# A change to a kernel

A Trainium2 kernel in Tile. Each change is traced through the code before it is run; then its result is given, and at the end why.

## The reference

~~~python
import math
import jax, jax.numpy as jnp
from jax import lax
import numpy as np
D_MODEL = 1024
BATCH = 1
SEQ = 2048
DEPTH = 1
PLE_DIM = 256
ROPE_THETA = 10000.0
RMS_EPS = 1e-6
Q_BLOCK = 128
D_MIX = D_MODEL
DIFF_WIDTH = D_MIX // 2
DIFF_HEADS = 4
DIFF_HD = DIFF_WIDTH // (2 * DIFF_HEADS)
MLA_WIDTH = D_MIX - DIFF_WIDTH
MLA_HEADS = 8
MLA_NOPE = 64
MLA_ROPE = 32
MLA_V = MLA_WIDTH // MLA_HEADS
MLA_Q_LORA = 384
MLA_KV_LORA = 128
SPLIT_SIZES = (DIFF_WIDTH, DIFF_WIDTH, DIFF_WIDTH, DIFF_WIDTH,
               MLA_Q_LORA, MLA_KV_LORA, MLA_ROPE, MLA_WIDTH)
D_IN = sum(SPLIT_SIZES)
kernel_name = "hymba_diffattn_mla_parallel_heads"
def rms_norm(x, g):
    xf = x.astype(jnp.float32)
    y = xf * lax.rsqrt(jnp.mean(xf * xf, axis=-1, keepdims=True) + RMS_EPS)
    return (y * g.astype(jnp.float32)).astype(x.dtype)
def rope(x, pos):
    d = x.shape[-1]
    inv = ROPE_THETA ** (-jnp.arange(0, d, 2, dtype=jnp.float32) / d)
    ang = pos.astype(jnp.float32)[..., None] * inv
    cos = jnp.cos(ang)[:, :, None, :]
    sin = jnp.sin(ang)[:, :, None, :]
    xf = x.astype(jnp.float32)
    x1, x2 = xf[..., : d // 2], xf[..., d // 2:]
    return jnp.concatenate([x1 * cos - x2 * sin, x2 * cos + x1 * sin], axis=-1).astype(x.dtype)
def to_blocks(t):
    b, s = t.shape[:2]
    return t.reshape(b, s // Q_BLOCK, Q_BLOCK, *t.shape[2:]).swapaxes(0, 1)
def from_blocks(t):
    nb, b, blk = t.shape[:3]
    return t.swapaxes(0, 1).reshape(b, nb * blk, *t.shape[3:])
def causal_probs(scores, start, seq):
    q_idx = start + jnp.arange(Q_BLOCK)
    k_idx = jnp.arange(seq)
    mask = k_idx[None, :] <= q_idx[:, None]
    return jax.nn.softmax(jnp.where(mask, scores, -jnp.inf), axis=-1)
def diff_attention(q, k, v, lam, pos):
    b, s, h, _, d = q.shape
    q = rope(q.reshape(b, s, 2 * h, d), pos).reshape(b, s, h, 2, d)
    k = rope(k.reshape(b, s, 2 * h, d), pos).reshape(b, s, h, 2, d)
    scale = d ** -0.5
    def block(args):
        qb, start = args
        sc = jnp.einsum('bqhmd,bkhmd->mbhqk', qb, k).astype(jnp.float32) * scale
        pr = causal_probs(sc, start, s)
        a = pr[0] - lam * pr[1]
        return jnp.einsum('bhqk,bkhe->bqhe', a.astype(v.dtype), v)
    starts = jnp.arange(s // Q_BLOCK) * Q_BLOCK
    return from_blocks(lax.map(block, (to_blocks(q), starts)))
def mla_attention(q_nope, q_rope, k_nope, k_rope, v):
    s = q_nope.shape[1]
    scale = (MLA_NOPE + MLA_ROPE) ** -0.5
    def block(args):
        qn, qr, start = args
        sc = (jnp.einsum('bqhd,bkhd->bhqk', qn, k_nope)
              + jnp.einsum('bqhr,bkr->bhqk', qr, k_rope)).astype(jnp.float32) * scale
        pr = causal_probs(sc, start, s)
        return jnp.einsum('bhqk,bkhd->bqhd', pr.astype(v.dtype), v)
    starts = jnp.arange(s // Q_BLOCK) * Q_BLOCK
    return from_blocks(lax.map(block, (to_blocks(q_nope), to_blocks(q_rope), starts)))
def setup_inputs(seed: int = 0) -> dict:
    key = jax.random.key(seed)
    ks = jax.random.split(key, 16)
    nrm = jax.random.normal
    f32 = jnp.float32
    x = nrm(ks[0], (BATCH, SEQ, D_MODEL), f32)
    p = nrm(ks[1], (DEPTH, BATCH, SEQ, PLE_DIM), f32)
    offset = jax.random.randint(ks[2], (BATCH, 1), 0, 1024, dtype=jnp.int32)
    positions = (offset + jnp.arange(SEQ, dtype=jnp.int32)[None, :]).astype(jnp.int32)
    norm_g = 1.0 + 0.02 * nrm(ks[3], (DEPTH, D_MODEL), f32)
    w_in = nrm(ks[4], (DEPTH, D_MODEL, D_IN), f32) * D_MODEL ** -0.5
    diff_lambda = 0.1 * nrm(ks[5], (DEPTH, 4, DIFF_HD), f32)
    diff_subln_g = 1.0 + 0.02 * nrm(ks[6], (DEPTH, 2 * DIFF_HD), f32)
    mla_q_norm_g = 1.0 + 0.02 * nrm(ks[7], (DEPTH, MLA_Q_LORA), f32)
    w_uq = nrm(ks[8], (DEPTH, MLA_Q_LORA, MLA_HEADS * (MLA_NOPE + MLA_ROPE)), f32) * MLA_Q_LORA ** -0.5
    mla_kv_norm_g = 1.0 + 0.02 * nrm(ks[9], (DEPTH, MLA_KV_LORA), f32)
    w_ukv = nrm(ks[10], (DEPTH, MLA_KV_LORA, MLA_HEADS * (MLA_NOPE + MLA_V)), f32) * MLA_KV_LORA ** -0.5
    w_out = nrm(ks[11], (DEPTH, D_MIX, D_MODEL), f32) * D_MIX ** -0.5
    w_ple = nrm(ks[12], (DEPTH, PLE_DIM, D_MODEL), f32) * PLE_DIM ** -0.5
    w_ple_gate = nrm(ks[13], (DEPTH, D_MODEL, D_MODEL), f32) * D_MODEL ** -0.5
    final_norm_g = 1.0 + 0.02 * nrm(ks[14], (D_MODEL,), f32)
    return {"x": x, "p": p, "positions": positions, "norm_g": norm_g, "w_in": w_in,
            "diff_lambda": diff_lambda, "diff_subln_g": diff_subln_g,
            "mla_q_norm_g": mla_q_norm_g, "w_uq": w_uq, "mla_kv_norm_g": mla_kv_norm_g,
            "w_ukv": w_ukv, "w_out": w_out, "w_ple": w_ple, "w_ple_gate": w_ple_gate,
            "final_norm_g": final_norm_g}
def reference(x, p, positions, norm_g, w_in, diff_lambda, diff_subln_g, mla_q_norm_g, w_uq,
              mla_kv_norm_g, w_ukv, w_out, w_ple, w_ple_gate, final_norm_g):
    b, s, _ = x.shape
    offsets = [int(o) for o in np.cumsum(SPLIT_SIZES)[:-1]]
    h = x
    for i in range(DEPTH):
        n = rms_norm(h, norm_g[i])
        proj = n @ w_in[i]
        dq, dk, dv, dgate, cq, ckv, kr, mgate = jnp.split(proj, offsets, axis=-1)
        lq1, lk1, lq2, lk2 = diff_lambda[i].astype(jnp.float32)
        lam_init = 0.8 - 0.6 * math.exp(-0.3 * i)
        lam = jnp.exp(jnp.sum(lq1 * lk1)) - jnp.exp(jnp.sum(lq2 * lk2)) + lam_init
        od = diff_attention(dq.reshape(b, s, DIFF_HEADS, 2, DIFF_HD),
                            dk.reshape(b, s, DIFF_HEADS, 2, DIFF_HD),
                            dv.reshape(b, s, DIFF_HEADS, 2 * DIFF_HD), lam, positions)
        od = rms_norm(od, diff_subln_g[i]) * (1.0 - lam_init)
        od = od.reshape(b, s, DIFF_WIDTH) * jax.nn.silu(dgate)
        q = (rms_norm(cq, mla_q_norm_g[i]) @ w_uq[i]).reshape(b, s, MLA_HEADS, MLA_NOPE + MLA_ROPE)
        q_nope = q[..., :MLA_NOPE]
        q_rope = rope(q[..., MLA_NOPE:], positions)
        kv = (rms_norm(ckv, mla_kv_norm_g[i]) @ w_ukv[i]).reshape(b, s, MLA_HEADS, MLA_NOPE + MLA_V)
        k_nope, v = kv[..., :MLA_NOPE], kv[..., MLA_NOPE:]
        k_rope = rope(kr[:, :, None, :], positions)[:, :, 0, :]
        om = mla_attention(q_nope, q_rope, k_nope, k_rope, v).reshape(b, s, MLA_WIDTH)
        om = om * jax.nn.silu(mgate)
        h = h + jnp.concatenate([od, om], axis=-1) @ w_out[i]
        h = h + (p[i] @ w_ple[i]) * jax.nn.sigmoid(h @ w_ple_gate[i])
    return rms_norm(h, final_norm_g)
_drawn_inputs = setup_inputs
def setup_inputs(seed=0):
    import zlib
    import numpy as np
    out = dict(_drawn_inputs(seed))
    spreads = {}
    factors = {'norm_g': 4.945,
     'diff_lambda': 3.1,
     'diff_subln_g': 8.0,
     'mla_q_norm_g': 8.0,
     'mla_kv_norm_g': 8.0,
     'final_norm_g': 2.873}
    for name, (base, spread) in spreads.items():
        noise = np.random.default_rng([zlib.crc32(name.encode()), seed]).standard_normal(out[name].shape)
        drawn = base * np.exp(spread * noise) if base else spread * noise
        out[name] = __import__('jax').numpy.asarray(drawn.astype(out[name].dtype))
    for name, factor in factors.items():
        out[name] = (out[name] * factor).astype(out[name].dtype)
    return out
~~~

## The kernel

This version passes the check below. Parts that the changes do not touch are left out, as marked.

~~~python
from contextlib import ExitStack
from functools import partial
import concourse.bass as bass
import concourse.tile as tile
from concourse import mybir
from concourse._compat import with_exitstack
F32 = mybir.dt.float32
F32R = mybir.dt.float32r
BF16 = mybir.dt.bfloat16
I32 = mybir.dt.int32
AF = mybir.ActivationFunctionType
ALU = mybir.AluOpType
AX = mybir.AxisListType
PSUM = bass.MemoryType.PSUM
DRAM = bass.MemoryType.DRAM
P = 128
S = 2048
D = 1024
KT = D // P
NB = S // P
NT = S // 512
# ... lines 22 to 28 left out
MAGIC = 12582912.0
PI_LO = 3.1415925
MARGIN = 20
RHO = 0.95
SLACK = 0.8
QB = 3
HE = 6
WN = 6
PES = 4
PEL = (3,)
SUB = 3
# ... lines 40 to 46 stand in the diff
    fa = fb = 0.0
    while i < len(a) or j < len(b):
        if j >= len(b) or (i < len(a) and fa + a[i][0] / ta <= fb + b[j][0] / tb):
            fa += a[i][0] / ta
            a[i][1]()
            i += 1
        else:
            fb += b[j][0] / tb
            b[j][1]()
            j += 1
@with_exitstack
def tile_hymba(ctx, tc, a, out):
    nc = tc.nc
    V, A, G, T = nc.vector, nc.scalar, nc.gpsimd, nc.tensor
    dram = ctx.enter_context(tc.tile_pool(name="dram", bufs=1, space=DRAM))
    def scratch(name, shape, dt=F32):
        return dram.tile(shape, dt, name=name)
    dq_s = [[scratch(f"dq_s{m}{t}", [2, 4, P, 512]) for t in range(NT)] for m in range(2)]
    dv_s = [scratch(f"dv_s{t}", [512, 512]) for t in range(NT)]
    gate_s = [scratch(f"gate_s{b}", [P, D]) for b in range(NB)]
    tab_s = [scratch(f"tab_s{t}", [2, P, 512]) for t in range(NT)]
    rr_s = scratch("rr_s", [NB, P])
    kr_s = [scratch(f"kr_s{t}", [2, 33, 512]) for t in range(NT)]
    q_s = [[scratch(f"q_s{p}{t}", [2, P, 512]) for t in range(NT)] for p in range(4)]
    k_s = [[scratch(f"k_s{p}{t}", [2, P, 512]) for t in range(NT)] for p in range(4)]
    v_s = [scratch(f"v_s{t}", [4, P, D]) for t in range(NT)]
# ... lines 73 to 78 stand in the diff
    nc.sync.dma_start(out=norm_g, in_=a["norm_g"])
    qg = const.tile([P, 3], F32, name="qg")
    kg = const.tile([P, 1], F32, name="kg")
    ident_b = const.tile([P, P], BF16, name="ident_b")
    mask_b = const.tile([P, P], BF16, name="mask_b")
    ones = const.tile([P, 1], F32, name="ones")
    V.memset(ones, 1.0)
    half = const.tile([P, NB], F32, name="half")
    V.memset(half, -0.5)
    hpi = const.tile([P, 1], F32, name="hpi")
    V.memset(hpi, TWO_PI / 4)
    r_all = const.tile([P, NB], F32, name="r_all")
    neglam = const.tile([P, 1], F32, name="neglam")
    sg = const.tile([P, P], F32, name="sg")
    def rsqrt_mean(dst, ss, n, w):
        V.tensor_scalar(dst, ss, scalar1=1.0 / n, scalar2=EPS, op0=ALU.mult, op1=ALU.add)
        G.tensor_tensor(dst, dst, half[:, :w], op=ALU.pow)
    def split_ps(hi, lo, ps):
        A.copy(hi, ps)
        V.tensor_sub(lo, ps, hi.bitcast(F32))
    xpool = ctx.enter_context(tc.tile_pool(name="xpool", bufs=6))
    KV = {}
    def load_pair(pr):
        def keys(t):
            if t == 0:
                KV[pr] = [xpool.tile([P, 2, NT, 512], F32R, name="kall", tag="big") for _ in range(2)]
            for e in range(2):
                for i in range(2):
                    x = KV[pr][e][:, i, t]
                    nc.sync.dma_start(out=x[0:64].bitcast(F32), in_=k_s[pr][t][i, 64 * e:64 * e + 64])
                    nc.sync.dma_start(out=x[64:97 - i].bitcast(F32), in_=kr_s[t][i, 0:33 - i])
        def vals(t):
            if t == 0:
                v = xpool.tile([P, NT, 4, 2, 130], F32R, name="vall", tag="vbig", bufs=2)
                KV[pr].append(v)
                G.memset(v[:, :, :, :, 128:130].bitcast(F32), 1.0)
# ... lines 115 to 118 left out
        return [lambda t=t: keys(t) for t in range(NT)], [lambda t=t: vals(t) for t in range(NT)]
    def keys_of(pr, e, c):
        return KV[pr][e][:, 0, c], KV[pr][e][:, 1, c]
    QH = {}
    QL = {}
# ... lines 124 to 126 left out
    def load_q(pr, t, tiles=None):
        for e in range(2):
            if tiles is None:
                qh, ql = (home["sb"].tile([P, 512], F32R, name=f"Q{x}", tag=f"Q{x}{e}", bufs=QB) for x in "HL")
            else:
                qh, ql = tiles[:, e, 0], tiles[:, e, 1]
# ... lines 133 to 137 left out
    def prep(pr, t):
        box = {}
        def rmax(e, j, c):
            if (e, j, c) == (e, 0, 0):
                box[e] = home["sb"].tile([P, 4, 4], F32, name="mx", tag="mx", bufs=2)
            q = QH[pr, t, e][0:96, j * P:(j + 1) * P]
            w = 512 if c < t else (j + 1) * P
            pm = home["ps"].tile([P, 512], F32, name="pm", tag=home["tag"])
# ... lines 146 to 155 left out
                m4 = home["sb"].tile([P, 4], F32, name="m4", tag="m4", bufs=2)
                V.reduce_max(m4, box[e][:, :, :t + 1], axis=AX.X)
            pm = home["ps"].tile([P, 512], F32, name="pm4", tag=home["tag"])
# ... lines 159 to 166 left out
    with ExitStack() as c1:
        first = c1.enter_context(ExitStack())
        raw = first.enter_context(tc.tile_pool(name="p1raw", bufs=3))
        tab = first.enter_context(tc.tile_pool(name="p1t", bufs=1))
        sm = first.enter_context(tc.tile_pool(name="p1s", bufs=1))
# ... lines 172 to 175 left out
        ev = c1.enter_context(tc.tile_pool(name="p1ev", bufs=7, side="right"))
        ps = c1.enter_context(tc.tile_pool(name="p1ps", bufs=5, space=PSUM))
        pst = c1.enter_context(tc.tile_pool(name="p1pst", bufs=3, space=PSUM))
# ... lines 179 to 181 left out
        def load_x(t, k):
            if k == 0:
                tg = dict(tag="big") if t < 3 else dict(tag="vbig", bufs=2)
                xh[t] = xpool.tile([P, KT, 512], F32R, name=f"xh{t}", **tg)
                xl[t] = xpool.tile([P, KT, 512], F32R, name=f"xl{t}", **tg)
            xr = (raw if t > 0 else ev).tile([P, 512], F32, name="xr", tag="raw" if t > 0 else "e")
# ... lines 188 to 205 left out
                h = wpool.tile([P, 512], F32R, name="wh", tag="wh")
                l = wpool.tile([P, 512], F32R, name="wl", tag="wl")
# ... lines 208 to 214 left out
            pt = ps.tile([P, 512], F32, name="ps")
# ... lines 216 to 230 left out
        pf = sm.tile([P, NB], F32, name="pf", bufs=1)
# ... lines 232 to 243 left out
        def tables():
# ... lines 245 to 248 left out
            ld = ev.tile([P, 4, 64], F32, name="ld", tag="e")
# ... lines 250 to 263 left out
            for c in range(S // 256):
                sl = slice(c * 256, (c + 1) * 256)
# ... lines 266 to 289 left out
        wg = load_w(1536, 512, also=0)
# ... lines 291 to 294 left out
        def gate_evac(b, pt, c0, w, g0):
            gt = ev.tile([P, 512], F32, name="gt", tag="e")
# ... lines 297 to 309 left out
        wg, wn = wn, load_w(0, 512)
# ... lines 311 to 316 left out
        for m in range(2):
            wg, wn = wn, (load_w(512, 512) if m == 0 else load_w(2560, 272))
# ... lines 319 to 324 left out
                    pt = ps.tile([P, 512], F32, name="ps")
# ... lines 326 to 344 left out
        wg, wn = wn, load_w(2832, 272)
# ... lines 346 to 358 left out
        wg, wn = wn, load_w(2048, 512)
        def k_turn(t):
            tp = pst.tile([P, 512], F32, name="tpk", tag="tp")
# ... lines 362 to 410 left out
        def turn(b):
            t, cx = b // 4, cxs[b]
            if b % 4 == 0:
                cT[t] = xpool.tile([P, 2, 4, 512], F32R, name=f"cT{t}", tag="big")
            tp = pst.tile([P, 4, P], F32, name="tpc", tag="tp")
            for j in range(4):
                T.transpose(tp[:, j], cx[:, j * P:(j + 1) * P], ident)
            o = (b % 4) * P
            split_ps(cT[t][:, 0, :, o:o + P], cT[t][:, 1, :, o:o + P], tp)
        def q_rotary(b):
            t, j = b // 4, b % 4
            pt = ps.tile([P, 512], F32, name="ps")
# ... lines 423 to 440 left out
        def q_turn(b):
            t, j, qn = b // 4, b % 4, qns.pop(b)
            tp = pst.tile([P, 2, P], F32, name="tpq", tag="tp")
            for hf in range(2):
                T.transpose(tp[:, hf], qn[:, hf * P:(hf + 1) * P], ident)
            qh = ev.tile([P, 2, P], F32R, name="qrh", tag="e")
            ql = ev.tile([P, 2, P], F32R, name="qrl", tag="e")
# ... lines 448 to 450 left out
        box = []
        pair0 = load_pair(0)
        home.update(sb=upw, ps=pst, tag="tp", row=partial(ev.tile, tag="e"))
        maxes = []
        def stage():
            if not box:
                box.append(xpool.tile([P, 4, 2, 512], F32R, name="stage", tag="big"))
            box.append(None)
            return box[0][:, len(box) % 4]
        def up(t):
            c = cT[t]
            def keys(pr):
                pk = ps.tile([P, 512], F32, name="ps")
                wh, wl = (x[:, pr * P:(pr + 1) * P] for x in uk[0])
                T.matmul(pk, lhsT=wh, rhs=c[:, 0, 3], start=True, stop=False)
                T.matmul(pk, lhsT=wh, rhs=c[:, 1, 3], start=False, stop=False)
                T.matmul(pk, lhsT=wl, rhs=c[:, 0, 3], start=False, stop=True)
                put(pk, k_s[pr][t])
            def queries(pr):
                pq = ps.tile([P, 512], F32, name="ps")
                for k in range(3):
                    wh, wl = (x[:, k, pr * P:(pr + 1) * P] for x in (uqh, uql))
# ... lines 473 to 481 left out
                pv = ps.tile([P, 512], F32, name="ps")
# ... lines 483 to 491 left out
        turned, fresh, ups = 0, [], []
        for b in range(NB + 3):
            n = min(b, NB, max(0, 2 * (b - 3)))
            if b < NB:
# ... lines 496 to 500 left out
            fresh = list(range(turned, n))
            for x in fresh:
                turn(x)
# ... lines 504 to 506 left out
            if b in (12, 16):
                pair0[0].pop(0)()
            if b == NB:
                q0 = xpool.tile([P, 2, 2, 2, 512], F32R, name="q0", tag="vbig", bufs=2)
                for t in range(2):
                    load_q(0, t, q0[:, t])
                    maxes += [f for x in prep(0, t) for _, _, f in x]
                pair0[1].pop(0)()
                pair0[1].pop(0)()
            ups = ups[n_up:] + [f for t in range(turned // 4, n // 4) for f in up(t)]
            turned = n
        for i, f in enumerate(ups):
# ... lines 519 to 521 left out
            maxes = maxes[2:]
            if len(ups) - 1 - i == 12:
                pair0[0].pop(0)()
                pair0[1].pop(0)()
            if len(ups) - 1 - i == 9:
                pair0[0].pop(0)()
        for g in maxes:
            g()
        pair0[1].pop(0)()
    heads = {}
    def load_head(h):
# ... lines 533 to 550 stand in the diff
        sb = c2.enter_context(tc.tile_pool(name="p2s", bufs=2, reuse_waits="tile"))
        ps_m = c2.enter_context(tc.tile_pool(name="p2psm", bufs=3, space=PSUM, reuse_waits="tile"))
        ps_s = c2.enter_context(tc.tile_pool(name="p2pss", bufs=3, space=PSUM, reuse_waits="tile"))
        ps_o = c2.enter_context(tc.tile_pool(name="p2pso", bufs=1, space=PSUM, reuse_waits="tile"))
        home.update(sb=sb, ps=ps_m, tag="m", row=partial(sb.tile, tag="mr", bufs=4))
        s3 = c2.enter_context(tc.tile_pool(name="p2s3", bufs=6, reuse_waits="tile"))
        waiting = []
        def defer(n, f, who):
            waiting.append([n, f, who])
        def tick():
            for x in waiting:
                x[0] -= 1
            while waiting and min(x[0] for x in waiting) <= 0:
                i = next(i for i, x in enumerate(waiting) if x[0] <= 0)
                waiting.pop(i)[1]()
        sel = wp.tile([P, 65], F32, name="sel")
        V.memset(sel[:, 0:64], 0.0)
        V.memset(sel[:, 64:65], 1.0)
        selh = wp.tile([P, 65], F32R, name="selh")
        V.tensor_copy(selh, sel)
        class Run:
# ... lines 572 to 579 left out
            def scores(self, kc):
                pr, t, e = self.pr, self.t, self.e
                qh, ql = QH[pr, t, e], QL[pr, t, e]
                pt = ps_s.tile([P, 512], F32, name="pst")
                ph = s3.tile([P, 512], F32R, name="ph", tag="ph", bufs=LAG + GAP + 2)
                c, j, o = self.where(kc)
                kh, kl = (x[:, j * P:(j + 1) * P] for x in keys_of(pr, e, c))
                T.matmul(pt[:, o:], lhsT=kh[0:97], rhs=qh[0:97, o:], start=True, stop=False)
                T.matmul(pt[:, o:], lhsT=kh[0:96], rhs=ql[0:96, o:], start=False, stop=False)
                T.matmul(pt[:, o:], lhsT=kl[0:96], rhs=qh[0:96, o:], start=False, stop=(c < t))
# ... lines 590 to 604 left out
            def error(self, kc, pt, ph, o):
                pl = s3.tile([P, 512], F32R, name="pl", tag="pl")
                self.p[kc] = ph, pl
                V.tensor_sub(pl[:, o:], pt[:, o:], ph[:, o:].bitcast(F32))
            def av(self, kc):
# ... lines 610 to 612 left out
                ph, pl = self.p.pop(kc)
                c, j, o = self.where(kc)
                vv = KV[self.pr][2][:, c, j, self.e]
# ... lines 616 to 627 left out
            def store(self):
                while any(x[2] is self for x in waiting):
# ... lines 630 to 639 left out
        def stream(runs):
            seq = [(r, kc) for r in runs for kc in range(r.n)]
            when, at = {}, -1
            first = 0
            for i, (r, kc) in enumerate(seq):
                if kc == 0:
                    first = i
                at = i + LAG if first == 0 else max(i + LAG, first + LAG + GAP + kc // 2)
                when.setdefault(at, []).append(i)
            main, start, late, i = [], [], {}, 0
            while i < len(seq) or any(x >= i for x in when) or any(x >= i for x in late):
# ... lines 651 to 656 left out
                for x in when.get(i, ()):
                    r, kc = seq[x]
                    w = 1 - r.where(kc)[2] / 512
                    main.append((0.47 * w, 0, lambda r=r, kc=kc: r.av(kc)))
                    if kc == r.n - 1:
                        main.append((0.9, 0.7, r.gather))
                        late[i + DROP] = r
                if i in late:
                    main.append((0.4, 0.6, late[i].store))
                i += 1
            assert len(late) == len(runs)
            return main, start
        steps = [(pr, t) for pr in range(4) for t in range(NT)]
        main, start = stream([Run(pr, t, e) for pr, t in steps for e in range(2)])
        side, loads = [], []
        for i, (pr, t) in enumerate(steps):
            early = start[max(0, 2 * (i - QB + 1))]
            if i > 1:
                loads.append((early, lambda pr=pr, t=t: load_q(pr, t)))
# ... lines 676 to 683 left out
        for p in reversed(range(len(main))):
            pe, dve, _ = main[p]
            slack = min(slack + RHO * pe - dve, SLACK)
            while n >= 0 and slack > 0 and start[side[n][0]] - MARGIN >= p:
                pe, dve, _ = side[n][2]
                slack += RHO * pe - dve
                place[n] = max(p, start[max(0, side[n][1])])
                n -= 1
        for n in range(1, len(side)):
            place[n] = max(place[n], place[n - 1])
        tail = load_head(0)
        a0 = start[2 * len(steps) - 2]
        todo = [(p, -1, f) for p, f in loads] + [(p, 0, x[2][2]) for p, x in zip(place, side)] + [(p, 2, x[2]) for p, x in enumerate(main)]
        todo += [(a0 + (len(main) - a0) * j // len(tail), 3, x[1]) for j, x in enumerate(tail)]
        for _, kind, f in sorted(todo, key=lambda x: x[:2]):
            f()
            if kind == 2:
# ... lines 701 to 713 stand in the diff
        s3 = c3.enter_context(tc.tile_pool(name="p3s3", bufs=3, reuse_waits="tile"))
        pp = c3.enter_context(tc.tile_pool(name="p3p", bufs=1, reuse_waits="tile"))
# ... lines 716 to 737 stand in the diff
        def step(new=()):
            for x in late:
                x[0] -= 1
            due = [x for x in late if x[0] <= 0]
            late[:] = [x for x in late if x[0] > 0] + [list(x) for x in new]
            for _, f in due:
                f()
        def block(h, b):
            tasks = []
            t, j = b // 4, b % 4
            n = (b + 1) * P
            nu = (n + 1023) // 1024
            st = {}
            def unit(m, u):
                hd = heads[h]
                if m == 0 and u == 0:
# ... lines 754 to 760 stand in the diff
                    cw = min(512, w - c * 512)
# ... lines 762 to 770 stand in the diff
                V.tensor_reduce(nm[:, m, u:u + 1], pu[:, :w], op=ALU.max, axis=AX.X, negate=True)
                if u == 1:
                    V.tensor_tensor(nm[:, m, 1:2], nm[:, m, 0:1], nm[:, m, 1:2], op=ALU.min)
                def expo():
                    A.activation(st[m][:, u * 1024:u * 1024 + w], pu[:, :w], AF.Exp, bias=nm[:, m, u:u + 1],
                                 accum_out=st["s"][:, m, u:u + 1])
                step([(1, expo)] + ([(2, combine)] if (m, u) == (1, nu - 1) else []))
            def combine():
                ssum, nm = st["s"], st["n"]
                if nu == 2:
                    f = sm.tile([P, 2], F32, name="f", tag="f", bufs=4)
                    V.tensor_sub(f, nm[:, :, 1], nm[:, :, 0])
                    A.activation(f, f, AF.Exp)
# ... lines 784 to 788 left out
                V.scalar_tensor_tensor(cc, ssum[:, 0, 0:1], rc[:, 1:2], neglam, op0=ALU.mult, op1=ALU.mult)
                if nu == 2:
                    V.tensor_mul(f[:, 1:2], f[:, 1:2], cc)
                    sl = slice(0, 1024)
                    for m in range(2):
                        G.tensor_scalar(st[m][:, sl], st[m][:, sl], scalar1=f[:, m:m + 1], scalar2=0.0, op0=ALU.mult,
                                        op1=ALU.add)
                    G.tensor_add(st[0][:, sl], st[0][:, sl], st[1][:, sl])
                sl = slice((nu - 1) * 1024, n)
                V.scalar_tensor_tensor(st[0][:, sl], st[1][:, sl], cc, st[0][:, sl], op0=ALU.mult, op1=ALU.add)
                probs[h, b] = st[0], rc[:, 0:1]
# ... lines 800 to 805 stand in the diff
            st = {}
            nk = 2 * g + 2
            def turn(u):
                if u == 0:
                    st["po"] = ps_o.tile([P, 256], F32, name="pod")
                    st["p"] = [probs[h, 2 * g + j] for j in range(2)]
                tp = ps_t.tile([P, 2, 256], F32, name="tpa", tag="tpa")
                ah = s3.tile([P, 2, 256], F32, name="ah", tag="ah")
                st[u] = ah
                for i in range(2):
                    kc = 2 * u + i
                    for j in range(2):
                        if kc <= 2 * g + j:
                            T.transpose(tp[:, i, j * P:(j + 1) * P], st["p"][j][0][:, kc * P:(kc + 1) * P], ident)
                if u < g:
                    A.copy(ah, tp)
                else:
                    A.copy(ah[:, 0], tp[:, 0])
                    A.copy(ah[:, 1, P:], tp[:, 1, P:])
# ... lines 825 to 831 stand in the diff
            def finish():
                ot = sb.tile([P, 256], F32, name="otd", tag="otd", bufs=1)
                A.copy(ot, st["po"])
                pz = ps_t.tile([P, 2, 256], F32, name="pzd", tag="tpa")[:, 0]
                s4 = sb.tile([P, 2], F32, name="s4", tag="s4")
                junk = sb.tile([P, P], F32, name="junkd", tag="junkd", bufs=1)
                for j in range(2):
                    T.transpose(pz[:, j * P:(j + 1) * P], ot[:, j * P:(j + 1) * P], ident)
                zo = sb.tile([P, 256], F32, name="zo", tag="otd", bufs=1)
                A.copy(zo, pz)
                for j in range(2):
                    A.activation(junk, zo[:, j * P:(j + 1) * P], AF.Square, scale=st["p"][j][1], accum_out=s4[:, j:j + 1])
                def scale():
                    zt = sb.tile([P, 2, P], F32, name="ztd", tag="ztd", bufs=1)
                    for j in range(2):
                        V.tensor_mul(s4[:, j:j + 1], s4[:, j:j + 1], st["p"][j][1])
                        V.scalar_tensor_tensor(zt[:, j], zo[:, j * P:(j + 1) * P], s4[:, j:j + 1], sg, op0=ALU.mult,
                                               op1=ALU.mult)
                    nc.sync.dma_start(out=zd_s[g][:, h * P:(h + 1) * P].rearrange("(j p) d -> p j d", p=P), in_=zt)
                ends[:] = [lambda: rsqrt_mean(s4, s4, P, 2), scale]
            for u in range(g + 2):
                if u <= g:
                    tasks.append((0.45, lambda u=u: turn(u)))
                if u > 0:
# ... lines 856 to 886 stand in the diff
        rg = c4.enter_context(tc.tile_pool(name="p4g", bufs=2, reuse_waits="tile"))
        sb = c4.enter_context(tc.tile_pool(name="p4s", bufs=2, reuse_waits="tile"))
        rp = c4.enter_context(tc.tile_pool(name="p4r", bufs=1, reuse_waits="tile"))
# ... lines 890 to 907 stand in the diff
                for sl in (slice(0, 512), slice(512, 1024)):
                    nc.sync.dma_start(out=wr[:, sl], in_=src[k * P:(k + 1) * P, sl])
                    A.copy(hi[k][:, sl], wr[:, sl])
# ... lines 911 to 918 stand in the diff
                    T.transpose(tp[:, j], src[:, k * P:(k + 1) * P], ident)
                split_ps(hi[:, g * 4:g * 4 + 4], lo[:, g * 4:g * 4 + 4], tp)
            return hi, lo
        def product(pt, xh_, xl_, wh, wl, kts, nc_=2):
            for c in range(nc_):
                sl = slice(c * D // nc_, (c + 1) * D // nc_)
                for k in range(kts):
                    T.matmul(pt[:, sl], lhsT=xh_[:, k], rhs=wh[k][:, sl], start=(k == 0), stop=False)
                    T.matmul(pt[:, sl], lhsT=xh_[:, k], rhs=wl[k][:, sl], start=False, stop=False)
                    T.matmul(pt[:, sl], lhsT=xl_[:, k], rhs=wh[k][:, sl], start=False, stop=(k == kts - 1))
        st = {}
        def load_mix(b):
# ... lines 931 to 965 stand in the diff
            product(p2, hh, hl, *wg, KT, parts)
            sg4 = rg.tile([P, D], F32, name="sg4", tag="sg4")
            s4 = sb.tile([P, 4], F32, name="s44", tag="s44")
# ... lines 969 to 975 stand in the diff
                V.tensor_add(s4[:, 0:2], s4[:, 0:2], s4[:, 2:4])
            V.tensor_add(s4[:, 0:1], s4[:, 0:1], s4[:, 1:2])
            rsqrt_mean(s4[:, 0:1], s4[:, 0:1], D, 1)
            for c in range(parts // 2):
                sl = slice(c * 2 * D // parts, (c + 1) * 2 * D // parts)
                V.scalar_tensor_tensor(sg4[:, sl], xr[:, sl], s4[:, 0:1], fg[:, sl], op0=ALU.mult, op1=ALU.mult)
                nc.sync.dma_start(out=out[b * P:(b + 1) * P, sl], in_=sg4[:, sl])
def kernel(x, p, positions, norm_g, w_in, diff_lambda, diff_subln_g, mla_q_norm_g, w_uq,
           mla_kv_norm_g, w_ukv, w_out, w_ple, w_ple_gate, final_norm_g):
    import numpy as np
# ... lines 986 to 994 left out
    arrays = {
        "x": x2,
        "xT": x2.T,
        "pT": np.asarray(p)[0, 0].T,
        "pos_row": pos,
        "pos_col": pos.reshape(NB, P).T,
        "norm_g": np.asarray(norm_g)[0].reshape(KT, P).T,
# ... lines 1002 to 1008 left out
        "w_out": np.asarray(w_out)[0],
        "w_ple": np.asarray(w_ple)[0],
# ... lines 1011 to 1026 left out
~~~

## The check

Each version is built for the chip and then run in the instruction-level simulator with its race detector on. The run must end, and the outputs must be finite and agree with the reference within bounds. A version can fail by a data race, a semaphore race, a deadlock, NaN or inf, wrong values, a read of memory that it has not written, or a refusal by the build. The simulator fills memory that was never written with NaN and refuses most reads of bytes that still belong to an earlier tile. Tile gives a tile its slot at its first write; tiles of one tag take their slots in the order in which the code first writes them, while other ready work may be reordered; a deadlock over slots is found when the kernel is built. The race detector takes semaphore waits and drains, with what follows from them, as order. Queue order serves between TensorE's matmuls and transposes, except in the row-tile case below; on another engine it does not order a compute instruction's write after an earlier compute instruction's read, whatever the distance. It also counts as data races, when nothing orders them, two engines on one PSUM bank and 32-partition quadrant, reads included; two matmuls from different row tiles of one tiling mode into one bank and quadrant; and two Pool instructions in which different Q7 cores both read or both write the same 16 partitions, the cores being counted from each operand's start partition. A wait on an engine's compute instruction covers its earlier compute instructions. Most reads of SBUF or PSUM bytes last written under another tensor's name are refused, padding included.

## Change 1, to the kernel above

~~~diff
--- before.py
+++ after.py
@@ -40,7 +40,12 @@
 LAG = 3
 GAP = 2
 DROP = 3
+TAIL_D = 0.15
 TAIL = 2
+def merged(a, b):
+    out = []
+    merge(*([(x[0], lambda x=x: out.append(x)) for x in y] for y in (a, b)))
+    return out
 def merge(a, b):
     ta, tb = sum(c for c, _ in a) or 1, sum(c for c, _ in b) or 1
     i = j = 0
@@ -73,6 +78,8 @@
     qr_s = [scratch(f"qr_s{t}", [2, 2, P, 512]) for t in range(NT)]
     zd_s = [scratch(f"zd_s{g}", [256, 512]) for g in range(NB // 2)]
     zm_s = [scratch(f"zm_s{t}", [512, 512]) for t in range(NT)]
+    h_s = [scratch(f"h_s{b}", [P, D]) for b in range(NB)]
+    ple_s = [scratch(f"ple_s{b}", [P, D]) for b in range(NB)]
     const = ctx.enter_context(tc.tile_pool(name="const", bufs=1))
     ident = const.tile([P, P], F32, name="ident")
     norm_g = const.tile([P, KT], F32, name="norm_g")
@@ -533,18 +540,28 @@
         ts = list(range(NT)) if h % 2 == 0 else list(reversed(range(NT)))
         hd = heads[h] = {}
         def begin():
-            for t in ts:
-                tg = dict(tag="vbig", bufs=2) if h % 2 == 1 and t >= 2 else dict(tag="big")
-                hd[t] = xpool.tile([P, 7, 512], F32R, name="hd", **tg)
-        def one(t, m, i):
-            for j in range(2 + i * 2):
-                nc.sync.dma_start(out=hd[t][64 * (j % 2):64 * (j % 2) + 64, 3 * m + i + j // 2].bitcast(F32),
-                                  in_=dq_s[i][t][j // 2 if i == 1 else j, h, m * 64:(m + 1) * 64, :])
+            for i in range(2):
+                x = xpool.tile([P, 8, 512], F32R, name="hd", tag="big")
+                for t in (2 * i, 2 * i + 1):
+                    hd[t] = x[:, 3 * (t % 2):3 * (t % 2) + 3]
+                hd["q", i] = x[:, 6:8].rearrange("p a s -> p (a s)").rearrange("p (m i s) -> p m i s", m=2, i=2)
+        def keys(t, i):
+            nc.sync.dma_start(out=hd[t][64 * i:64 * i + 64, 0:2].bitcast(F32),
+                              in_=dq_s[1][t][i, h].rearrange("(m p) s -> p m s", p=64))
         def val(t):
-            nc.sync.dma_start(out=hd[t][:, 6].bitcast(F32).rearrange("p (j d) -> p j d", d=P),
+            nc.sync.dma_start(out=hd[t][:, 2].bitcast(F32).rearrange("p (j d) -> p j d", d=P),
                               in_=dv_s[t][:, h * P:(h + 1) * P].rearrange("(j p) d -> p j d", p=P))
-        tasks = [(0, begin)] + [(0.5, lambda t=t, m=m, i=i: one(t, m, i)) for m in range(2) for i in range(2) for t in ts]
+        tasks = [(0, begin)] + [(0.2, lambda g=g: load_dq(h, g)) for g in groups(h)[:2]]
+        tasks += [(0.5, lambda t=t, i=i: keys(t, i)) for t in ts for i in range(2)]
         return tasks + [(0.1, lambda t=t: val(t)) for t in ts]
+    def groups(h):
+        return list(range(NB // 2)) if h % 2 == 0 else list(reversed(range(NB // 2)))
+    def load_dq(h, g):
+        q, t, o = heads[h]["q", g % 2], g // 2, g % 2 * 256
+        for i in range(2):
+            for r in range(2):
+                nc.sync.dma_start(out=q[64 * r:64 * r + 64, :, i].bitcast(F32),
+                                  in_=dq_s[0][t][i, h, :, o:o + 256].rearrange("(m p) s -> p m s", p=64))
     SC_M = 96.0 ** -0.5
     with ExitStack() as c2:
         wp = c2.enter_context(tc.tile_pool(name="p2k", bufs=1, reuse_waits="tile"))
@@ -701,13 +718,12 @@
                 tick()
         while waiting:
             tick()
-    def mix(b, zg, gt):
-        t, o = b // 4, (b % 4) * P
-        nc.sync.dma_start(out=zg[:, 0:512], in_=zd_s[b // 2][b % 2 * P:(b % 2 + 1) * P, :])
-        nc.sync.dma_start(out=zg[:, 512:1024], in_=zm_s[t][o:o + P, :])
-        nc.sync.dma_start(out=gt, in_=gate_s[b])
-        for g in range(2):
-            G.tensor_mul(zg[:, g * 512:(g + 1) * 512], zg[:, g * 512:(g + 1) * 512], gt[:, g * 512:(g + 1) * 512])
+    def mix(zg, gt, src, b, c):
+        nc.sync.dma_start(out=zg, in_=src)
+        nc.sync.dma_start(out=gt, in_=gate_s[b][:, c * 512:(c + 1) * 512])
+        G.tensor_mul(zg, zg, gt)
+    def zd_of(b):
+        return zd_s[b // 2][b % 2 * P:(b % 2 + 1) * P, :]
     with ExitStack() as c3:
         sm = c3.enter_context(tc.tile_pool(name="p3m", bufs=4, reuse_waits="tile"))
         sb = c3.enter_context(tc.tile_pool(name="p3s", bufs=2, reuse_waits="tile"))
@@ -716,22 +732,68 @@
         ps_s = c3.enter_context(tc.tile_pool(name="p3pss", bufs=2, space=PSUM, reuse_waits="tile"))
         ps_t = c3.enter_context(tc.tile_pool(name="p3pst", bufs=2, space=PSUM, reuse_waits="tile"))
         ps_o = c3.enter_context(tc.tile_pool(name="p3pso", bufs=1, space=PSUM, reuse_waits="tile"))
+        ps_f = c3.enter_context(tc.tile_pool(name="p3psf", bufs=1, space=PSUM, reuse_waits="tile"))
         nc.sync.dma_start(out=sg, in_=a["subln_g"].partition_broadcast(P))
         V.tensor_scalar_mul(sg, sg, 1.0 - LAM_INIT)
         wt = {}
-        def load_out():
-            tasks = []
-            def piece(n):
-                k, c = n // 4, n % 4
-                if n % 8 == 0:
-                    wt[k // 2] = xpool.tile([P, 2, 2, D], F32R, name="wo", tag="big")
-                w = wt[k // 2]
+        def load_split_w(name, src, k0, kts, tg):
+            def piece(k, c):
+                if k % 2 == 0 and c == 0 and (name, k // 2) not in wt:
+                    wt[name, k // 2] = xpool.tile([P, 2, 2, D], F32R, name=name, **tg)
+                w = wt[name, k // 2]
                 sl = slice(c * 256, (c + 1) * 256)
                 ws = sb.tile([P, 256], F32, name="ws", tag="ws", bufs=3)
-                nc.sync.dma_start(out=ws, in_=a["w_out"][k * P:(k + 1) * P, sl])
+                nc.sync.dma_start(out=ws, in_=src[(k0 + k) * P:(k0 + k + 1) * P, sl])
                 A.copy(w[:, k % 2, 0, sl], ws)
                 V.tensor_sub(w[:, k % 2, 1, sl], ws, w[:, k % 2, 0, sl].bitcast(F32))
-            return [(0.3, lambda n=n: piece(n)) for n in range(4 * KT)]
+            return [lambda k=k, c=c: piece(k, c) for k in range(kts) for c in range(4)]
+        def part(name, kts):
+            return [[wt[name, k // 2][:, k % 2, i] for k in range(kts)] for i in range(2)]
+        def side_work(wk, wz, b):
+            tasks = []
+            xr, pe, zm, gt = wk[:, 0:1024], wk[:, 1024:2048], wk[:, 2048:2560], wk[:, 2560:3072]
+            pr = wk[:, 3072:3328].rearrange("p (k s) -> p k s", s=P)
+            zh, zl, ph, pl = (wz[:, o:n].rearrange("p (k s) -> p k s", s=P)
+                              for o, n in ((0, 512), (512, 1024), (1024, 1280), (1280, 1536)))
+            box = {}
+            def load():
+                nc.sync.dma_start(out=xr, in_=a["x"][b * P:(b + 1) * P, :])
+                mix(zm, gt, zm_s[b // 4][b % 4 * P:(b % 4 + 1) * P, :], b, 1)
+            def turn():
+                tp = ps_t.tile([P, 4, P], F32, name="tpf", tag="tpa")
+                for k in range(4):
+                    T.transpose(tp[:, k], zm[:, k * P:(k + 1) * P], ident)
+                split_ps(zh, zl, tp)
+            def load_p():
+                nc.sync.dma_start(out=pr, in_=a["pT"][:, b * P:(b + 1) * P].rearrange("(k p) s -> p k s", p=P))
+            def split_p():
+                G.tensor_copy(ph, pr)
+                G.tensor_sub(pl, pr, ph.bitcast(F32))
+            def mul(name, xs, kts, c, n0, n1, end):
+                wh, wl = part(name, kts)
+                sl = slice(c * 512, (c + 1) * 512)
+                steps = [(x, w[k]) for k in range(kts) for x, w in ((xs[0][:, k], wh), (xs[0][:, k], wl), (xs[1][:, k], wh))]
+                if n0 == 0:
+                    box[0] = ps_f.tile([P, 512], F32, name="pf")
+                for n in range(n0, n1):
+                    T.matmul(box[0], lhsT=steps[n][0], rhs=steps[n][1][:, sl], start=(n == 0), stop=(n == len(steps) - 1))
+                if n1 == len(steps):
+                    end(sl)
+            def add(sl):
+                V.tensor_add(xr[:, sl], box[0], xr[:, sl])
+                if sl.start:
+                    nc.sync.dma_start(out=h_s[b], in_=xr)
+            def keep(sl):
+                A.copy(pe[:, sl], box[0])
+                if sl.start:
+                    nc.sync.dma_start(out=ple_s[b], in_=pe)
+            tasks += [(1.5, load), (0, load_p), (0.7, turn)]
+            for c in range(2):
+                tasks += [(0.94, lambda c=c, n=n: mul("wm", (zh, zl), 4, c, n, n + 4, add)) for n in (0, 4, 8)]
+            tasks.insert(-1, (0, split_p))
+            for c in range(2):
+                tasks += [(0.7, lambda c=c, n=n: mul("wp", (ph, pl), 2, c, n, n + 3, keep)) for n in (0, 3)]
+            return tasks
         probs = {}
         late = []
         ends = []
@@ -754,7 +816,7 @@
                     st["s"] = sm.tile([P, 2, 2], F32, name="ssum", tag="ssum", bufs=4)
                     st["n"] = sm.tile([P, 2, 2], F32, name="nm", tag="nm", bufs=4)
                 if u == 0:
-                    st[m] = pp.tile([P, S], F32, name="pb", tag=f"pb{m}", bufs=(6 if m == 0 else 2))
+                    st[m] = pp.tile([P, S], F32, name="pb", tag=f"pb{m}", bufs=(5 if m == 0 else 2))
                 pu = ps_s.tile([P, 1024], F32, name="pu")
                 w = min(1024, n - u * 1024)
                 for c in range((w + 511) // 512):
@@ -762,9 +824,9 @@
                     kc = 2 * u + c
                     last = kc == t
                     o = pu[:, c * 512:c * 512 + cw]
-                    q = hd[t][:, 3 * m, j * P:(j + 1) * P]
-                    T.matmul(o, lhsT=q, rhs=hd[kc][:, 3 * m + 1, :cw], start=True, stop=False)
-                    T.matmul(o, lhsT=q, rhs=hd[kc][:, 3 * m + 2, :cw], start=False, stop=not last)
+                    qh, ql = (hd["q", b // 2 % 2][:, m, i, b % 2 * P:(b % 2 + 1) * P] for i in range(2))
+                    T.matmul(o, lhsT=qh, rhs=hd[kc][:, m, :cw], start=True, stop=False)
+                    T.matmul(o, lhsT=ql, rhs=hd[kc][:, m, :cw], start=False, stop=not last)
                     if last:
                         T.matmul(o[:, cw - P:cw], lhsT=ident_b, rhs=mask_b, start=False, stop=True)
                 nm = st["n"]
@@ -800,6 +862,10 @@
             for u, m in ((u, m) for u in range(nu) for m in range(2)):
                 w = min(1024, n - u * 1024)
                 tasks.append((w / 512 * 0.45 + 0.1, lambda m=m, u=u: unit(m, u)))
+            order = groups(h)
+            at = 2 + order.index(b // 2)
+            if b % 2 == 1 and at < len(order):
+                tasks.append((0, lambda: load_dq(h, order[at])))
             return tasks
         def weigh(h, g):
             tasks = []
@@ -825,7 +891,7 @@
             def mul(u):
                 for i in range(2):
                     kc = 2 * u + i
-                    vv = heads[h][kc // 4][:, 6, (kc % 4) * P:(kc % 4 + 1) * P].bitcast(F32)
+                    vv = heads[h][kc // 4][:, 2, (kc % 4) * P:(kc % 4 + 1) * P].bitcast(F32)
                     o = P if kc == nk - 1 else 0
                     T.matmul(st["po"][:, o:], lhsT=vv, rhs=st[u][:, i, o:], start=(kc == 0),
                              stop=(kc == nk - 1))
@@ -856,31 +922,45 @@
                     tasks.append((0.86, lambda u=u: mul(u - 1)))
             tasks.append((0.1, finish))
             return tasks
-        order = [(h, g if h % 2 == 0 else NB // 2 - 1 - g) for h in range(4) for g in range(NB // 2)]
+        order = [(h, g) for h in range(4) for g in groups(h)]
         blocks = [(h, 2 * g + j) for h, g in order for j in range(2)]
         LEAD = 3
-        for x in blocks[:LEAD]:
-            merge(block(*x), [])
-        pending, wload = [], load_out()
+        def finish_late():
+            while late:
+                step()
+        def next_end():
+            if ends:
+                ends.pop(0)()
+        def last_mix():
+            box["mixed"] = xpool.tile([P, 2, 512], F32, name="mixed", tag="vbig", bufs=2)
+            mix(box["mixed"][:, 0], box["mixed"][:, 1], zd_of(NB - 1), NB - 1, 0)
+        box = {}
+        main = [x for y in blocks[:LEAD] for x in block(*y)]
+        pending = load_head(1)
+        pending.pop(0)[1]()
+        wt["wp", 0] = xpool.tile([P, 2, 2, D], F32R, name="wp", tag="big")
+        wk = xpool.tile([P, 4096], F32, name="wk", tag="big")
+        wz = pp.tile([P, 1536], F32R, name="wz")
         for i, (h, g) in enumerate(order):
-            if i % 8 == 0 and h < 3:
+            if i % 8 == 0 and 0 < h < 3:
                 pending = load_head(h + 1)
-            if h == 3:
-                pending, wload = pending + wload[:WN], wload[WN:]
             n = -(-len(pending) // max(1, HE - i % 8)) if h < 3 else len(pending)
             ld, pending = pending[:n], pending[n:]
             nxt = [x for y in blocks[LEAD + 2 * i:LEAD + 2 * i + 2] for x in block(*y)]
-            while not nxt and late:
-                step()
-            for n, f in zip((2, 4), ends):
-                nxt.insert(n, (0, f))
+            if not nxt:
+                main.append((0, finish_late))
+            for n in (2, 4):
+                nxt.insert(n, (0, next_end))
             if i == len(order) - 2:
-                mixed = xpool.tile([P, 2, D], F32, name="mixed", tag="vbig", bufs=2)
-                mix(NB - 1, mixed[:, 0], mixed[:, 1])
-            both = []
-            merge([(c, lambda x=(c, f): both.append(x)) for c, f in weigh(h, g)],
-                  [(c, lambda x=(c, f): both.append(x)) for c, f in ld])
-            merge(both, nxt)
+                main.append((0, last_mix))
+            main += merged(merged(weigh(h, g), ld), nxt)
+        fill = [(0.3, f) for f in load_split_w("wm", a["w_out"], 4, 4, dict(tag="vbig", bufs=2))]
+        fill += [(0.3, f) for f in load_split_w("wp", a["w_ple"], 0, 2, {})]
+        fill += [x for b in range(NB) for x in side_work(wk, wz, b)]
+        wd = load_split_w("wd", a["w_out"], 0, 4, dict(tag="big"))
+        rest = sum(c for c, _ in fill) * TAIL_D / (1 - TAIL_D)
+        fill += [(rest / len(wd), f) for f in wd]
+        merge(main, fill)
         for f in ends:
             f()
     with ExitStack() as c4:
@@ -890,18 +970,14 @@
         wp = c4.enter_context(tc.tile_pool(name="p4w", bufs=1, reuse_waits="tile"))
         ps = c4.enter_context(tc.tile_pool(name="p4ps", bufs=3, space=PSUM, reuse_waits="tile"))
         pst = c4.enter_context(tc.tile_pool(name="p4pst", bufs=2, space=PSUM, reuse_waits="tile"))
-        wo = [[wt[k // 2][:, k % 2, i] for k in range(KT)] for i in range(2)]
-        turned = xpool.tile([P, 2, KT, P], F32R, name="turned", tag="vbig", bufs=2)
-        wg, wl = [[], []], [[], []]
+        wo, mixed = part("wd", 4), box["mixed"]
+        turned = xpool.tile([P, 2, 4, P], F32R, name="turned", tag="vbig", bufs=2)
+        wg = [[], []]
         for k in range(KT):
             if k % 2 == 0:
-                tg = dict(tag="vbig", bufs=2) if k >= 4 else dict(tag="big")
-                w = xpool.tile([P, 2, 2, D], F32R, name="wg", **tg)
+                w = xpool.tile([P, 2, 2, D], F32R, name="wg", tag="big")
             for i in range(2):
                 wg[i].append(w[:, k % 2, i])
-        for i in range(2):
-            for k in range(2):
-                wl[i].append(wp.tile([P, D], F32R, name=f"wl{i}{k}"))
         def load_split(hi, lo, src, kts):
             for k in range(kts):
                 wr = rg.tile([P, D], F32, name="wr4", tag="sg4")
@@ -911,8 +987,9 @@
                     V.tensor_sub(lo[k][:, sl], wr[:, sl], hi[k][:, sl].bitcast(F32))
         fg = wp.tile([P, D], F32, name="fg")
         def transpose_split(src, nm, bufs, to=None):
-            hi, lo = to or [rp.tile([P, KT, P], F32R, name=nm + x, tag=nm + x, bufs=bufs) for x in "hl"]
-            for g in range(2):
+            n = src.shape[-1] // 512
+            hi, lo = to or [rp.tile([P, 4 * n, P], F32R, name=nm + x, tag=nm + x, bufs=bufs) for x in "hl"]
+            for g in range(n):
                 tp = pst.tile([P, 4, P], F32, name="tp4", tag="tp4")
                 for j in range(4):
                     k = g * 4 + j
@@ -931,35 +1008,28 @@
             if b == NB - 1:
                 zg = mixed[:, 0]
             else:
-                zg = sb.tile([P, D], F32, name="zg", tag="zg")
-                mix(b, zg, sb.tile([P, D], F32, name="gt4", tag="gt4", bufs=1))
+                zg = sb.tile([P, 512], F32, name="zg", tag="zg")
+                mix(zg, sb.tile([P, 512], F32, name="gt4", tag="gt4", bufs=1), zd_of(b), b, 0)
             xr = sb.tile([P, D], F32, name="xr4", tag="xr4")
-            nc.sync.dma_start(out=xr, in_=a["x"][b * P:(b + 1) * P, :])
-            pr = sb.tile([P, 2, P], F32, name="pr4", tag="pr4", bufs=1)
-            nc.sync.dma_start(out=pr, in_=a["pT"][:, b * P:(b + 1) * P].rearrange("(k p) s -> p k s", p=P))
-            ph = rp.tile([P, 2, P], F32R, name="ph4", tag="ph4")
-            pl = rp.tile([P, 2, P], F32R, name="pl4", tag="pl4")
-            V.tensor_copy(ph, pr)
-            V.tensor_sub(pl, pr, ph.bitcast(F32))
-            st[b] = zg, xr, ph, pl
+            nc.sync.dma_start(out=xr, in_=h_s[b])
+            pe = sb.tile([P, D], F32, name="pe4", tag="pe4")
+            nc.sync.dma_start(out=pe, in_=ple_s[b])
+            st[b] = zg, xr, pe
         zh, zl = transpose_split(mixed[:, 0], "zt4", 2, (turned[:, 0], turned[:, 1]))
         load_mix(NB - 1)
-        load_split(*wl, a["w_ple"], 2)
         load_split(*wg, a["w_gate"], KT)
         nc.sync.dma_start(out=fg, in_=a["final_g"].partition_broadcast(P))
         for b in reversed(range(NB)):
-            zg, xr, ph, pl = st.pop(b)
+            zg, xr, pe = st.pop(b)
             if b > 0:
                 load_mix(b - 1)
             p1 = ps.tile([P, D], F32, name="p1", tag="p4")
-            product(p1, zh, zl, *wo, KT)
+            product(p1, zh, zl, *wo, 4)
             for c in range(2):
                 sl = slice(c * 512, (c + 1) * 512)
                 V.tensor_add(xr[:, sl], p1[:, sl], xr[:, sl])
             if b > 0:
                 zh, zl = transpose_split(st[b - 1][0], "zt4", 2)
-            p3 = ps.tile([P, D], F32, name="p3", tag="p4")
-            product(p3, ph, pl, *wl, 2)
             hh, hl = transpose_split(xr, "ht4", 1)
             p2 = ps.tile([P, D], F32, name="p2", tag="p4")
             parts = 2 if b > 0 else 4
@@ -969,7 +1039,7 @@
             for c in range(parts):
                 sl = slice(c * D // parts, (c + 1) * D // parts)
                 A.activation(sg4[:, sl], p2[:, sl], AF.Sigmoid)
-                V.tensor_mul(sg4[:, sl], p3[:, sl], sg4[:, sl])
+                V.tensor_mul(sg4[:, sl], pe[:, sl], sg4[:, sl])
                 V.tensor_add(xr[:, sl], xr[:, sl], sg4[:, sl])
                 A.activation(sg4[:, sl], xr[:, sl], AF.Square, accum_out=s4[:, c:c + 1])
             if parts == 4:
~~~

### Trace

1. The hunks in order:
 - Helper `merged` and constant `TAIL_D`.
 - DRAM scratch `h_s`, `ple_s`.
 - `load_head` now takes two "big" tiles `[P, 8, 512]` per head, with `load_dq` and `groups`.
 - `mix` is cut to half width, and `zd_of` is added.
 - Phase 3 gets `ps_f`, `load_split_w`, `side_work`, `wk`, `wz`.
 - `pb0` goes from 6 to 5 buffers.
 - Score operands become `qh`, `ql` against one key slot. Values move from slot 6 to slot 2.
 - The phase 3 driver becomes one list `main`, merged with `fill`; deferred ends become `next_end`.
 - Phase 4 loses `wl` and `p3`, and reads `h_s` and `ple_s`.

2. PSUM in phase 3: `pu` is 4 KiB, so 2 banks x 2 = 4; `ps_t` 1 x 2 = 2; `ps_o` 1; `ps_f` 1. That makes 8 of 8, which fits. In SBUF `pb` drops from 8 x 8 KiB to 7 x 8 KiB and `wz` adds 6 KiB, a net fall of 2 KiB. In phase 4 `wl` gives back 16 KiB, `pe4` takes 8 KiB, and `zg`, `gt4`, `pr4` shrink. Space closes.

3. "big" slots, 6 of them. Is there a cycle?
 - Head 0 (2), head 1 (2), `wp`, `wk` make 6.
 - Head 2 begins at i = 8, after `weigh(0, 7)` at i = 7. Head 3 begins at i = 16, after head 1.
 - `wd` stands in the last 15% of `fill`. The last quarter or so of `main` is head 3, so head 2's two slots are free by then.
 - Phase 4: `wd` 2 + `wg` 4 = 6, as `wk`, `wp` and head 3 end.
 - "vbig": `wm` takes 2. `mixed` is written at i = 30, after the last `mul("wm", ...)`; `turned` takes the other slot. No cycle.

4. `pb0` with 5 buffers: step i merges `weigh` of blocks 2i, 2i+1 with blocks 2i+3, 2i+4. Live are 2i..2i+4, exactly 5. Every `turn` of step i is emitted before block 2i+5, and `finish` reads only `rc`. This closes without a spare.

5. Score layout. Before: q slot = [hi; lo] against [k0; k0] and [k1; k1]. Now: `load_dq` puts q[i] in both halves and `keys` puts [k0; k1], so qh and ql each multiply k0 + k1. The four products are the same. The view of `x[:, 6:8]` is 1024 = 2 x 2 x 256, which fits. Slot `g % 2` is reloaded for `order[at]`, two groups on, after block b odd has emitted its units. For head 0: g = 0 done loads g = 2 into slot 0. The last groups have `at` of 8 or 9 and load nothing. Correct.

6. `side_work`: `xr` gets x, then both `add` halves, then the store when `sl.start` is 512. `pe` likewise through `keep`. `split_p` stands before the last wm `mul`, so it precedes the wp products. GpSimd touches only SBUF (`pr`, `ph`, `pl`, `zm`, `gt`), so the Trainium skill's PSUM rule ("PSUM — Partial Sum Buffer") is kept. Phase 4 reads `h_s[b]` for rows 4..7 of `w_out` plus x, and `wd` supplies rows 0..3. The algebra agrees.

7. The ends. Before, `for n, f in zip((2, 4), ends): nxt.insert(n, (0, f))` inserted the functions themselves. Now `next_end` does `ends.pop(0)()` at run time, while `finish` does `ends[:] = [...]`. Can a `finish` run before the two pops of its predecessor's ends? If so, that predecessor's `rsqrt_mean` and `scale` vanish. The order comes from `merged(merged(weigh(h, g), ld), nxt)`.
 - Ordinary step, i = 29: `weigh(3, 2)`; blocks 61 and 62 are (3,3) and (3,0), costs 0.55, 0.55, 0.2125, 0.2125. nxt = [t, t, E, t, E, t]. The second E stands at 1.3125 / 1.525 = 0.861, below the 1.0 of `finish`, so both pops come first. Fine.
 - Last, i = 31: nxt = [E, E] with cost 0, and weigh's first task has positive cost, so both pops come first. Fine.

8. i = 30 is order (3, 1). `blocks[63:65]` holds only (3, 1): n = 256, nu = 1, two tasks of 256/512 * 0.45 + 0.1 = 0.325. `at` = 2 + 7 = 9, so no `load_dq`. `insert(2)` and `insert(4)` both land at the end: nxt = [t0, t1, E, E]. `ld` is empty, since `pending` was emptied at i = 24.
 `weigh(3, 1)` costs: 0.45, 0.45, 0.86, 0.86, 0.1; ta = 2.72. Running sums: 0.165, 0.331, 0.647, 0.963, 1.0.
 Merge: 0.165 <= 0.5 takes a; 0.331 <= 0.5 takes a; 0.647 > 0.5 takes t0, fb = 0.5. Then 0.647 <= 1.0 takes a; 0.963 <= 1.0 takes a. Now `finish` at about 1.0 meets t1 at exactly 0.5 + 0.5 = 1.0 (tb = 2c, so c/tb is exactly 0.5).

9. The rounding decides step 8. In units of 2^-55, where 1.0 is ...963968: 0.45/ta = 5960646565637421; twice that is 11921293131274842. 0.86/ta = 11391457880995960. The third sum is ...270802, a tie rounded to ...270800; the fourth is 34704208893266760. 0.1/ta = 1324588125697204.75, giving 36028797018963964.75, rounded to ...964. This is just below 1.0, so `<=` holds and `finish` goes first. Rounding the tie upwards would give 1.0 itself, which also satisfies `<=`.

10. What follows: `finish` of (3, 1) overwrites `ends`, which still held the two functions of (3, 2). Then t1 runs, and E, E pop the ends of (3, 1). At i = 31 both E find nothing (`if ends`), and the final loop runs the ends of (3, 0). `scale` for (3, 2) never runs, and the outer `merge(main, fill)` keeps the order of `main`, so nothing restores it. `zd_s[2][:, 384:512]` is never written. The other heads' columns of `zd_s[2]` are.

11. Reader: `zd_of(b)` for b = 4 and 5 loads all 512 columns of `zd_s[2]` in `load_mix`. The unwritten DRAM holds the fill, NaN. What is read there goes through `G.tensor_mul` in `zg`, then the transposes, `product`, `xr`, and feeds the output rows of blocks 4 and 5. The tensor is a DRAM scratch read as F32, not SBUF or PSUM, so the fault likely shows as NaN rather than as a refusal over ownership.

12. Weighing: slots, banks, layout and the new side work close. The lost ends are fixed by Python order when the kernel is traced, hence certain on every schedule. The missing store leaves NaN in a DRAM scratch that phase 4 reads. The forecast is NaN met on the way or in the output; the nearest alternative is the same fault reported as a read of unwritten memory.

Verdict before the run: it produces NaN or inf (chance of passing: 5 in 100).

### Result

The version produced NaN or inf.

~~~text
NonfiniteError: zd_s2_136 has 16384 nan elements, 25%
~~~

## Trying a fix

Steps 8 to 11 found it. The 16384 NaN elements are 128 rows by 128 columns, 25% of one 128 by 512 read of `zd_s[2]`: head 3's lost `scale`. A repair can run the predecessor's ends before `finish` overwrites `ends`; draining there covers every merge order.

~~~diff
--- before.py
+++ after.py
@@ -897,4 +897,6 @@
                              stop=(kc == nk - 1))
             def finish():
+                while ends:
+                    next_end()
                 ot = sb.tile([P, 256], F32, name="otd", tag="otd", bufs=1)
                 A.copy(ot, st["po"])
~~~

At i = 30 `finish` first runs both ends of (3, 2), then stores its own, which the two following `next_end` tasks run; the final loop serves (3, 0). Draining before `ot` also keeps the old `zo` read ahead of the next write to the single `otd` slot. No buffer is added. The remaining risk is a fault in blocks 5 to 0 of phase 4, or a race, that the NaN stop hid. Chance of passing: 88 in 100.

The patched version passed the check.

The run confirms that the lost store is back and that phase 4 then reads finite values in the simulator; the patched version was not run on a chip. The patch cures the fault. Where it drains, at i = 30, it gives up no part of the change. The driver is another place: both `next_end` could stand before the last unit of that trip.

## Why change 1 failed

The rule comes from the code: a list that holds callbacks not yet run may be overwritten by `ends[:] =` only once they have run or have been captured elsewhere. The old driver met it, since `for n, f in zip((2, 4), ends)` inserted the functions themselves into `nxt` before `finish` ran. `next_end` looks the list up only when it runs, so each trip that starts with ends not yet run must run both before its `finish` overwrites the list.

The fault would also stand on a chip: the missing DMA leaves whatever the DRAM held in the input of blocks 4 and 5, so their output rows are wrong. That is not run.

The trace in hindsight. The forecast was right, with the right cause. Steps 7 to 10 decided it, step 8 by reaching the meeting at 1.0 and step 9 by the rounding. Two details are false, and neither changes a conclusion. Step 8 says that `pending` was emptied at i = 24. `load_head(3)` fills it at i = 16, and `max(1, HE - i % 8)` is 1 at i = 21, so it is emptied there; `ld` is empty at i = 30 all the same. Step 2 says that `pr4` shrinks, but the diff removes it. The message settles the rounding of step 9 in favour of `finish`, and step 11's choice of NaN over a refusal. Step 3 rested on an estimate ("last quarter or so"). The patched version's pass supports its finding of no slot cycle and the closings of steps 2, 4, 5 and 6 in the simulator.

To carry over. When callbacks that were captured as values are instead popped from a shared list at run time, check at every trip, above all the short last ones and ties in the merge, that the list is drained before the next assignment overwrites it.
